# A change to a kernel

A Trainium2 kernel in raw Bass. Each change is traced through the code before it is run; then its result is given, and at the end why.

## The inputs

From the reference program:

~~~python
D_MODEL = 2048
BATCH = 1
SEQ = 256
DEPTH = 1
CTX_LEN = 256
GRID_W = 64
MIX_W = 2 * D_MODEL
SSD_W = MIX_W // 2
SSD_HEADS = 32
SSD_HEAD_DIM = SSD_W // SSD_HEADS
SSD_GROUPS = 8
SSD_STATE = 128
SSD_CHUNK = 128
CONV_W = 5
MLP_W = MIX_W - SSD_W
MLP_GROUPS = 16
MLP_GROUP_DIM = MLP_W // MLP_GROUPS
MLP_CHUNK = 128
GN = SSD_GROUPS * SSD_STATE
XBC_W = SSD_W + 2 * GN
DT_W = 2 * SSD_HEADS
IN_W = XBC_W + DT_W + SSD_W + 3 * MLP_W
EPS = 1e-6
DEPTH_2 = 2
N_EVEN = (DEPTH_2 + 1) // 2
N_ODD = DEPTH_2 // 2
A_HEAD_DIM = 64
A_HEADS = D_MODEL // 128
A_KV_HEADS = A_HEADS // 8
A_WIDTH = A_HEADS * A_HEAD_DIM
A_KV_WIDTH = A_KV_HEADS * A_HEAD_DIM
WINDOW = 128
A_BLOCK = 128
ROPE_THETA = 10000.0
B_HEAD_DIM = 128
B_HEADS = (D_MODEL // 2) // B_HEAD_DIM
B_WIDTH = B_HEADS * B_HEAD_DIM
B_CHUNK = 16
LB_FLOOR = 1e-30
C_HEAD_DIM = 128
C_HEADS = D_MODEL // C_HEAD_DIM
C_WIDTH = C_HEADS * C_HEAD_DIM
C_BLOCK = 128
EVEN_IN = sum(EVEN_SPLITS)
EVEN_MIX = A_WIDTH + B_WIDTH
def setup_inputs(seed=0):
    out = dict(first_inputs(seed))
    for name, value in second_inputs(seed + 1).items():
        if name != "x":
            out[name + "_2"] = value
    return out
def setup_inputs(seed=0):
    import zlib
    import numpy as np
    out = dict(_drawn_inputs(seed))
    spreads = {}
    factors = {'ctx': 4.622,
     'c_ctx': 4.426,
     'b_ada': 4.169,
     'g_post': 3.173,
     'conv_b': 8.0,
     'd_skip': 5.058,
     'g_ssd': 4.526,
     'g_v': 8.0,
     'b_s': 5.33,
     'g_mlp': 4.696,
     'ln_even_2': 4.652,
     'q_norm_a_2': 8.0,
     'k_norm_a_2': 8.0,
     'sinks_a_2': 7.825,
     'g_norm_b_2': 7.903,
     'ln_odd_2': 5.619}
    for name, (base, spread) in spreads.items():
        noise = np.random.default_rng([zlib.crc32(name.encode()), seed]).standard_normal(out[name].shape)
        drawn = base * np.exp(spread * noise) if base else spread * noise
        out[name] = __import__('jax').numpy.asarray(drawn.astype(out[name].dtype))
    for name, factor in factors.items():
        out[name] = (out[name] * factor).astype(out[name].dtype)
    return out
~~~

## The kernel

This version passes the check below. Parts that the changes do not touch are left out, as marked.

~~~python
import numpy as np
import concourse.bass as bass
from concourse import mybir
from contextlib import ExitStack
F32 = mybir.dt.float32
F32R = mybir.dt.float32r
ALU = mybir.AluOpType
ACT = mybir.ActivationFunctionType
AX = mybir.AxisListType
P = 128
D = 2048
KT = D // P
SEQ = 256
NT = SEQ // P
EPS = 1e-6
NCOL = 512
UPC = 8
GPC = 4
GRID_W, ROWS = 64, 4
SSD_W, HEADS, HD, GROUPS, STATE = 2048, 32, 64, 8, 128
RH = HEADS // GROUPS
GN = GROUPS * STATE
XBC_W = SSD_W + 2 * GN
# ... lines 24 to 44 left out
for _t, _rows in enumerate(VEC_TILES):
    _r = 0
# ... lines 47 to 58 left out
def constants():
# ... lines 60 to 65 left out
    parts = {
# ... lines 67 to 71 left out
    base = np.concatenate([np.asarray(parts[n]).astype(f) for n, _ in CONST], 1)
    lev = [(t == q)]
    for l in range(1, LEVELS + 1):
        s = 2 ** l
# ... lines 76 to 82 stand in the diff
    ("AK", 1, "tok", 256), ("AQ", 2, "tok", 512), ("BI", 2, "tok", 512), ("BG", 2, "tok", 512), ("AG", 2, "tok", 512),
    ("O2", 4, "tok", 512),
    ("CQ0", 1, "feat", 512), ("CK0", 1, "feat", 512), ("CV0", 1, "tok", 512),
# ... lines 86 to 103 stand in the diff
    return (q % 2) * D + (q // 2) * NCOL
PAIR0 = {"BQ0": 1, "BQ1": 1, "AQ": 1, "BI": 1, "BG": 1, "AG": 1, "O2": 1, "CQ0": 1, "CV0": 1, "CG": 1, "O3": 1}
def pair_of(ph, j):
    return (j + PAIR0.get(ph, 0)) % 2
# ... lines 108 to 115 stand in the diff
LEV0, LEV1 = 20, 38
HEAD_BEAT = 65
HGRN_BEAT = 74
TURN_BEAT = (94, 96, 98, 99, 101, 103, 105, 106)
_users = sorted([(HEAD_BEAT + 2 * h, "scores", h) for h in range(A_H)] + [(HGRN_BEAT + 2 * g, "hgrn", g) for g in range(4)]
                + [(b, "turn", x) for x, b in enumerate(TURN_BEAT)])
# ... lines 122 to 129 left out
def two_blocks_kernel(nc, ins, out):
    chunk0, c = {}, 0
    before, told = {}, {}
    uses, tells = [0] * 4, [0] * 4
    for name, n, mode, _ in PHASES:
        chunk0[name] = c
# ... lines 136 to 142 left out
    mode_of = {name: mode for name, _, mode, _ in PHASES}
    ncol_of = {name: ncol for name, _, _, ncol in PHASES}
# ... lines 145 to 153 left out
    def at(name, kb, shape, dt=F32):
        t = nc.alloc_sbuf_tensor_at(name, shape, dt, offset=base + int(kb * 1024))
        return t
    RAW = at("raw", 0, [P, 4, 2, NCOL])
    RAW6 = at("raw_first", 160, [P, 6, 2, NCOL])
    WHI = at("w_hi", 16, [P, 4, 2, NCOL], F32R)
    WLO = at("w_lo", 32, [P, 4, 2, NCOL], F32R)
    HHI = at("h_hi", 48, [P, 2, KT, SEQ], F32R)
    HLO = at("h_lo", 80, [P, 2, KT, SEQ], F32R)
# ... lines 163 to 181 left out
    ADR = at("ada_rows", 120, [P, 4, SEQ])
    SEA = at("pick_sum", 124, [P, 2, 2])
    SC = at("c_wide", 190, [P, KT, 32])
    VR = at("vec_rows", 184, [P, 4, P])
    HF = at("h_f", 186, [P, 2, 2 * SEQ])
    BT = at("bT", 112, [P, GROUPS, SEQ])
    CT = at("cT", 120, [P, GROUPS, SEQ])
# ... lines 189 to 194 stand in the diff
    XC = at("x_ctx", 184, [P, NT, 512])
    BG = at("b_grp", 188, [P, NT, 2, P])
    AW = at("dt_tmp", 120, [P, 4, 4, 64])
    A2 = at("dt_a_twice", 126, [P, NT, 2, 64])
    DTC = at("dt_cols", 124, [64, 2 * SEQ])
# ... lines 200 to 263 left out
    ACC = [nc.alloc_psum_tensor(f"acc{b}", [P, 512], F32) for b in range(4)]
    SB = [nc.alloc_psum_tensor(f"side{b}", [P, 512], F32) for b in range(4)]
    ctx = ExitStack()
    with ctx:
# ... lines 268 to 272 left out
        raw_in = [sem(f"raw_in{s}") for s in range(4)]
        ada_in, ada_used, hh_ok = [sem(f"ada_in{s}") for s in range(6)], sem("ada_used"), sem("hh_ok")
        hi_ready, lo_ready, unit_used = sem("hi_ready"), sem("lo_ready"), sem("unit_used")
        acc_done = [sem(f"acc_done{b}") for b in range(3)]
        acc_free = [sem(f"acc_free{b}") for b in range(4)]
        vec_turned, vec_ok, ada_done, ada_ok, mod_ok = sem("vec_turned"), sem("vec_ok"), sem("ada_done"), sem("ada_ok"), sem("mod_ok")
        ssq_ok, std_ok, xn_ok = sem("ssq_ok"), sem("std_ok"), sem("xn_ok")
        turned, h_ok = sem("turned"), sem("h_ok")
        act_seq, dve_seq, pool_step = sem("act_seq"), sem("dve_seq"), sem("pool_step")
        dtc_ok, dt_turned = sem("dtc_ok"), sem("dt_turned")
        z_ok, conv_ok, silu_ok, t_done, t_free = sem("z_ok"), sem("conv_ok"), sem("silu_ok"), sem("t_done"), sem("t_free")
# ... lines 284 to 308 left out
        qk_ok, cv_ok, n3_ok, z_done, ab_ok, spm_ok, sum_done, w3_ok, oc_done, oc_ok = (sem(n) for n in (
            "qk_ok", "cv_ok", "n3_ok", "z_done", "ab_ok", "spm_ok", "sum_done", "w3_ok", "oc_done", "oc_ok"))
# ... lines 311 to 317 stand in the diff
        block = ctx.enter_context(nc.Block())
        class Seq:
# ... lines 320 to 333 left out
        w_of = {
# ... lines 335 to 338 left out
        w_of = {n: w.rearrange("(t p) n -> p t n", p=P) for n, w in w_of.items()}
# ... lines 340 to 354 left out
        def split_steps(eng, one, ph, c, j, mid, evict, last=False, before_evict=3):
            n, nn = ncol_of[ph], next_ncol(ph, j)
            for u in range(3, UPC):
                one(c, u, n)
                if u in mid:
                    mid[u]()
            for u in range(before_evict):
                if not last:
                    one(c + 1, u, nn)
                if UPC + u in mid:
                    mid[UPC + u]()
            evict()
        @block.sync
        def _(sp):
            sp.dma_start(CON[:, 0:P], dram["const_a"][:, 0:P]).then_inc(con_in, 16)
            for pos, (kind, q, u) in enumerate(LOADS):
                if kind == "ada":
                    n = 8 * q + u
                    if n >= 6:
                        sp.wait_ge(ada_used, n - 5)
# ... lines 375 to 383 stand in the diff
            def load(ph, c, j, src, col, n, kt0=0, side=None):
                if not isinstance(c, int):
                    col = sp.snap(col)
                for u in range(UPC):
                    sp.wait_ge(lo_ready, c * UPC + u - 3)
                    k = (kt0 + 2 * u) % (w_of[src].shape[1])
                    sp.dma_start(RAW[:, u % 4, :, 0:n],
                                 w_of[src][:, k:k + 2, bass.ds(col, n)]).then_inc(raw_in[u % 4], 16)
                    if side is not None:
                        side(u)
            def run(ph, src, col, n=NCOL, count=None):
                cnt = count_of[ph] if count is None else count
                if cnt <= 2:
                    for j in range(cnt):
                        load(ph, chunk0[ph] + j, j, src, col + j * NCOL, n)
# ... lines 399 to 406 stand in the diff
            cV = chunk0["V"]
            load("V", cV, 0, "w_in", off + 2 * D, NCOL)
            sp.wait_ge(bg_ok, 4)
            sp.dma_start(WS[:], dram["w_s"][0].rearrange("g q k -> q g k")).then_inc(ws_in, 16)
            sp.wait_ge(st_done, 8)
            sp.dma_start(GV[:], dram["g_v"][0].partition_broadcast(P)).then_inc(gv_in, 16)
# ... lines 413 to 419 left out
            def gate_load(b):
                for n in range(32):
                    if GATE_BEAT[n] == b:
                        if n >= 3:
                            sp.wait_ge(gate_used, n - 2)
                        col = 2 * D + (n // 8) * NCOL
                        sp.dma_start(GS[:, n % 3], w_of["w_ada"][:, 2 * (n % 8):2 * (n % 8) + 2, col:col + NCOL]
                                     ).then_inc(gate_in[n % 3], 16)
            sp.wait_ge(h_turned, 8)
            for j in range(1, 8):
                if j == 2:
                    sp.dma_start(XR[:], dram["x"][0].rearrange("(t p) d -> p t d", p=P)).then_inc(xr_in, 16)
# ... lines 432 to 434 left out
            for name, at_, n in (("q_norm_a_2", 0, 64), ("k_norm_a_2", 64, 64), ("sinks_a_2", 128, 16)):
                sp.dma_start(NB[:, at_:at_ + n], dram[name][0].partition_broadcast(P)).then_inc(nb_in, 16)
            sp.dma_start(GNC[:], dram["g_norm_b_2"].rearrange("o p -> p o")).then_inc(nb_in, 16)
            sp.wait_ge(x_ok, 8)
            sp.dma_start(HM[:], dram["const_b"].rearrange("p (l q) -> p l q", l=8)).then_inc(hm_in, 16)
# ... lines 440 to 454 left out
            for j in range(4):
                sp.wait_ge(x_ok, 2 * j + 18)
                sp.dma_start(out[0].rearrange("(t p) d -> p t d", p=P)[:, :, j * NCOL:(j + 1) * NCOL],
                             X1[:, :, j * NCOL:(j + 1) * NCOL]).then_inc(stored, 16)
            sp.wait_ge(stored, 64)
        @block.tensor
# ... lines 461 to 481 stand in the diff
                        for kk in range(2):
                            kt = 2 * u + kk
                            w = (WHI[:, s, kk, b4 * P:(b4 + 1) * P], WLO[:, s, kk, b4 * P:(b4 + 1) * P])
                            h = (HHI[:, 0, kt, :], HLO[:, 0, kt, :])
                            for m, (l, r) in enumerate(passes(w, h)):
                                o = nc.tensor.matmul(ACC[b][:, (b4 % 2) * SEQ:(b4 % 2 + 1) * SEQ], l, r,
                                                     start=first and kk == 0 and m == 0 and b4 % 2 == 0,
# ... lines 489 to 502 stand in the diff
                        for kk in range(2):
                            kt = (2 * u + kk + turn) % KT
                            h = tuple(H[:, kt, t * P:(t + 1) * P] for H in left(kt0))
                            w = (WHI[:, s, kk, 0:n], WLO[:, s, kk, 0:n])
                            for m, (l, r) in enumerate(passes(h, w)):
# ... lines 508 to 516 left out
            def chunk(ph, c, j, i=0, hooks={}, kt0=0, first=True, last=True, pair=None, mode=None, turn=0, ahead={}):
                mode = mode_of[ph] if mode is None else mode
                pair = pair_of(ph, j) if pair is None else pair
                for u in range(UPC):
                    if u == 0 and first:
                        for b in banks_of(ph, mode_of[ph], j + 1 if mode == "tok2" else j):
                            n = before[ph, j][b]
                            if n or not isinstance(i, int):
                                pe.wait_ge(acc_free[b], i + n)
                    lastu = last and u == UPC - 1
                    if u in ahead:
                        ahead[u]()
                    done = unit(ph, c, u, pair, first and u == 0, lastu, kt0, mode, turn)
                    done[-1][1].then_inc(unit_used, 1)
                    if u in hooks:
                        hooks[u]()
            pe.wait_ge(con_in, 48)
            nc.tensor.transpose(SB[0][:, 0:32], VR[0:32, 0, :], con("ident", 32)[:, 0:32]).then_inc(vec_turned, 1)
            def turn_vec():
                pe.wait_ge(bc_in, 64)
                pe.wait_ge(vec_in, 16 * 12)
                pe.wait_ge(vec_ok, 1)
                for t, r in enumerate(VEC_ROWS):
                    o = nc.tensor.transpose(SB[0][:, t * P:t * P + r], VR[0:r, t, :], con("ident", r)[:, 0:r])
                o.then_inc(vec_turned, 1)
            pe.wait_ge(sc_ok, 3)
# ... lines 543 to 551 stand in the diff
                        o = nc.tensor.matmul(b[x:x + 32, 0:SEQ], SC[:, 2 * u + kk, :], RAW6[:, n % 6, kk, half * SEQ:(half + 1) * SEQ],
                                             start=u == 0, stop=u == UPC - 1, tile_position=(0, x))
# ... lines 554 to 565 stand in the diff
                if kt == 0:
                    pe.wait_ge(xn_ok, 4)
                if kt >= 4:
                    pe.wait_ge(xt_dve if kt % 2 else xt_act, kt // 2 - 1)
                for t in range(4):
# ... lines 571 to 598 stand in the diff
            def turn_x(n, cb):
                pe.wait_ge(silu_ok, n + 1)
                pe.wait_ge(t_free, n - 3)
                for t in range(4):
                    o = nc.tensor.transpose(SB[cb][:, t * P:(t + 1) * P], CV[:, cb, t * P:(t + 1) * P], con("ident"))
# ... lines 604 to 634 left out
            def turn_dt():
                pe.wait_ge(dtc_ok, 1)
                pe.wait_ge(mod_ok, 4)
# ... lines 638 to 644 stand in the diff
            chunk("B1", chunk0["B1"], 0, hooks=hk)
            X0, C0 = chunk0["X"], chunk0["C"]
            hk = {3 + cb: (lambda cb=cb: turn_ctx_b(1, cb)) for cb in range(4)}
            hk[7] = lambda: (pe.wait_ge(t_free, 8), cums())
            chunk("X", X0, 0, hooks=hk)
# ... lines 650 to 743 left out
            def gate_rows(b):
                pe.wait_ge(mod_ok, 5 + b)
# ... lines 746 to 904 left out
            chunk("O2", C2 + cc, 0, kt0=1, turn=8, hooks=beats2(cc),
                  ahead={u: (lambda u=u: pe.wait_ge(y2_lo, 2 * u + 2)) for u in range(UPC)})
# ... lines 907 to 966 left out
            chunk("O3", C3 + 16, 0, kt0=KT, hooks=beats3(16),
                  ahead={u: (lambda u=u: pe.wait_ge(y2_lo, 16 + u + 1)) for u in range(UPC)})
            for j in range(1, 4):
                chunk("O3", C3 + 16 + j, j, kt0=KT)
        @block.scalar
# ... lines 972 to 978 stand in the diff
            vec_load(act, VEC_TILES[:1], 0, "c", con_in)
            act.wait_ge(vec_turned, 1)
            act.activation(VT[:, 0, 0:32], SB[0][:, 0:32], ACT.Silu).then_inc(vec_ok, 1)
            act.wait_ge(vec_ok, 1)
            act.copy(SC[:, :, 0:2], VT[:, 0, 0:32].rearrange("p (s k) -> p k s", s=2)).then_inc(sc_ok, 1)
            def vec_out():
# ... lines 985 to 989 left out
                act.copy(VT[:, 3, 0:rest[3]], SB[0][:, 3 * P:3 * P + rest[3]]).then_inc(vec_ok, 1)
                act.copy(IDR[:], con("ident"))
                act.copy(NEGR[:], CON[:, CAT["neg_f"]:CAT["neg_f"] + 256].rearrange("p (a b) -> p a b", a=2))
            def xt_out(kt):
                act.wait_ge(turned, kt + 1)
                act.copy(XT[:, :, kt, :], ACC[kt % 4][:].rearrange("p (a t) -> p a t", a=2)).then_inc(xt_act, 1)
# ... lines 996 to 1003 left out
            def modulate(kt):
                act.wait_ge(xt_dve if kt % 2 else xt_act, kt // 2 + 1)
                act.wait_ge(mod_ok, kt // 4 + 1)
                if kt >= 2:
                    act.wait_ge(h_ok, kt - 1)
                for dst in (HF[:, kt % 2, :].rearrange("p (a t) -> p a t", a=2), HHI[:, :, kt, :]):
                    for a in range(2):
# ... lines 1011 to 1022 stand in the diff
                for b4 in range(4):
                    b = 2 * (j % 2) + b4 // 2
                    full(act, ph, j, b)
                    act.wait_ge(conv_ok, n + b4 - 3)
                    act.copy(ZB[:, b4, 0:SEQ], ACC[b][:, (b4 % 2) * SEQ:(b4 % 2 + 1) * SEQ]).then_inc(z_ok, 1)
                    if b4 % 2:
                        act.wait_ge(z_ok, n + b4 + 1)
                        act.sem_inc(acc_free[b], 1)
            def silu_b(k, cb):
# ... lines 1032 to 1034 left out
                act.activation(CV[:, cb, SEQ:], CV[:, cb, SEQ:], ACT.Silu).then_inc(silu_ok, 1)
            def silu_x(n, cb):
                act.wait_ge(conv_ok, n + 1)
                act.activation(CV[:, cb, :], CV[:, cb, :], ACT.Silu).then_inc(silu_ok, 1)
            def silu_c(k, cb):
# ... lines 1040 to 1043 left out
                act.activation(CT[:, 4 * k + cb, :], CV[:, cb, 0:SEQ], ACT.Silu).then_inc(silu_ok, 1)
# ... lines 1045 to 1050 left out
            def cum_out():
                act.wait_ge(cums_done, 1)
                s = SB[2][:, 0:128].rearrange("p (t h) -> p t h", t=NT)
                act.copy(ACS[:, 0], s).then_inc(cums_ok, 1)
# ... lines 1055 to 1057 left out
                for r0 in (0, 32, 64, 96):
                    d = r0 // 32 % 2
                    o = act.copy(ART[r0:r0 + 32, :], SB[3][r0:r0 + 32, d * 256:(d + 1) * 256])
                o.then_inc(cums_ok, 1)
            def states_out(k):
                act.wait_ge(st_done, k * 2 + 1)
                for d in range(2):
# ... lines 1065 to 1076 stand in the diff
            vec_out()
# ... lines 1078 to 1093 stand in the diff
            split_steps(act, hi, "X", X0, 0, mid, H(evict_wide, 8, X0, 0, "X", 0))
            split_steps(act, hi, "X", X0 + 1, 1, {3: cum_out, **{4 + cb: H(silu_x, 8 + cb, cb) for cb in range(4)}},
                        H(evict_wide, 12, X0 + 1, 0, "X", 1))
# ... lines 1097 to 1099 left out
                split_steps(act, hi, "X", i + (X0 + 2), 0, mid, H(evict_wide, i * 4 + 16, 0, i, "X", 2))
            mid = {4 + cb: H(silu_x, 20 + cb, cb) for cb in range(4)}
            mid[3] = H(states_out, 2)
            split_steps(act, hi, "C", C0, 0, mid, H(evict_feat, 24, "C", 0))
            mid = {4 + cb: H(silu_c, 0, cb) for cb in range(4)}
            mid[3] = H(states_out, 3)
            split_steps(act, hi, "C", C0 + 1, 1, mid, H(evict_feat, 28, "C", 1))
            def acc_wait(ph, j, b, i=0):
                full(act, ph, j, b, i, 2)
            def v_out(j):
                for t in range(NT):
# ... lines 1111 to 1116 left out
                    act.sem_inc(acc_free[b], 1)
# ... lines 1118 to 1127 left out
            def cb_out(g):
                act.wait_ge(cb_done, g + 1)
                act.copy(CBS[:], SB[2][:].rearrange("p (k q) -> p k q", k=NT)).then_inc(cbs_ok, 1)
# ... lines 1131 to 1141 left out
            def gate_out(ph, j, i=0, n=0):
                for t in range(NT):
# ... lines 1144 to 1147 left out
                    act.activation(SG[:, t], ACC[b][:], ACT.Silu).then_inc(gate_ok, 1)
                    act.wait_ge(gate_ok, k + 1)
                    act.sem_inc(acc_free[b], 1)
# ... lines 1151 to 1165 left out
            def squares(src, ok, n_ok, col, done_, n_prev=0):
                act.wait_ge(ok, n_ok)
                for t in range(NT):
                    for q in range(4):
                        if n_prev + 4 * t + q:
                            act.wait_ge(done_, n_prev + 4 * t + q)
                        act.activation(DUMP[:], src[:, t, q * NCOL:(q + 1) * NCOL], ACT.Square,
                                       accum_out=STAT[:, col + 4 * t + q:col + 4 * t + q + 1]).then_inc(done_, 1)
# ... lines 1174 to 1176 left out
            def gate_row_out(b):
                act.wait_ge(gg_done, b + 1)
                act.copy(GG[:, b * NCOL:(b + 1) * NCOL], SB[b][:]).then_inc(gg_ok, 1)
# ... lines 1180 to 1256 left out
            def bf_out(hb):
# ... lines 1258 to 1260 left out
                for y in range(2):
                    b = 2 * pair_of(ph, 0) + y
                    acc_wait(ph, 0, b)
                    half = lambda T_: T_[:, hb, 2 * y:2 * y + 2, :].rearrange("p h t -> p (h t)")
# ... lines 1265 to 1267 left out
                    act.sem_inc(acc_free[b], 1)
# ... lines 1269 to 1276 left out
            def bq_out(hb):
                ph = f"BQ{hb}"
                for y in range(2):
# ... lines 1280 to 1287 left out
                    act.sem_inc(acc_free[b], 1)
# ... lines 1289 to 1299 left out
            def att_wide(hb):
                n = hb * 9 + 8
                act.wait_ge(at_done, n + 1)
                act.copy(AT8[:, hb], SB[2 * (n % 2)][:].rearrange("p (h q) -> p h q", h=4)).then_inc(aw_ok, 1)
            def ak_out():
                for t in range(NT):
# ... lines 1306 to 1308 left out
                    act.copy(AV[:, t, :], ACC[b][:, 128:256]).then_inc(aq_ok, 1)
                    act.wait_ge(aq_ok, t + 1)
                    act.sem_inc(acc_free[b], 1)
            def tok_out(ph, j, dst, s, n):
                for t in range(NT):
                    b = 2 * pair_of(ph, j) + t
                    acc_wait(ph, j, b)
                    act.copy(dst[:, t, j * NCOL:(j + 1) * NCOL], ACC[b][:]).then_inc(s, 1)
                    act.wait_ge(s, n + t + 1)
                    act.sem_inc(acc_free[b], 1)
# ... lines 1319 to 1324 left out
            def qt_out(n):
                act.wait_ge(aq_turned, n + 1)
                dst = KTT[:] if n == 0 else QT[:, 2 * n - 2:2 * n, :]
                act.copy(dst, SB[n % 4][0:64, :].rearrange("p (h t) -> p h t", h=2)).then_inc(qt_ok, 1)
# ... lines 1329 to 1334 left out
            def pt_out(h):
# ... lines 1336 to 1338 left out
                act.copy(PT[:, h % 2], SB[2 + h % 2][:, 0:384].rearrange("p (k q) -> p k q", k=3)).then_inc(pt_ok, 1)
# ... lines 1340 to 1348 left out
            def gate2(ph, j, n):
                for t in range(NT):
# ... lines 1351 to 1354 left out
                    act.activation(SG2[:, t], ACC[b][:], ACT.Silu).then_inc(gate_ok, 1)
                    act.wait_ge(gate_ok, n + t + 17)
                    act.sem_inc(acc_free[b], 1)
# ... lines 1358 to 1420 left out
            def quad_out(q, x):
# ... lines 1422 to 1424 left out
                for y in range(2):
# ... lines 1426 to 1434 left out
                    act.sem_inc(acc_free[b], 1)
# ... lines 1436 to 1448 left out
            def gate3(j):
                for t in range(NT):
# ... lines 1451 to 1454 left out
                    act.activation(SG3[:, t], ACC[b][:], ACT.Silu).then_inc(gate_ok, 1)
                    act.wait_ge(gate_ok, 2 * j + t + 25)
                    act.sem_inc(acc_free[b], 1)
            def y3_high(x):
                act.wait_ge(y2_turned, 8 + x + 1)
                act.copy(GHI[:, 2 * x:2 * x + 2, :].rearrange("p k t -> p (k t)"),
                         SB[2 + SIDE3_USER["turn", x] % 2][:]).then_inc(y2_hi, 1)
# ... lines 1462 to 1481 left out
            for j in range(4):
                split_steps(act, hi, "O3", C3 + 16 + j, j, {u: (lambda u=u: side3(8 * (16 + j) + u)) for u in range(3, 11)},
                            nothing, last=j == 3)
        @block.vector
        def _(dve):
            seq = Seq(dve, dve_seq)
            def lo(c, u, n):
                dve.wait_ge(hi_ready, c * UPC + (u + 1))
                dve.tensor_tensor(WLO[:, u % 4, :, 0:n], RAW[:, u % 4, :, 0:n],
                                  WHI[:, u % 4, :, 0:n].bitcast(F32), ALU.subtract).then_inc(lo_ready, 1)
            dve.sem_inc(gate_free, 2)
# ... lines 1493 to 1495 left out
            dve.tensor_tensor(SEA[:], pick[:, 0, :, 0:2], pick[:, 1, :, 0:2], ALU.add).then_inc(sc_ok, 1)
            def ada_out(q):
# ... lines 1498 to 1509 stand in the diff
                seq(o)
                k = slice(4 * r, 4 * r + 4)
                for s in range(2):
                    dve.tensor_copy(MOD[:, 2 + s, k], ADAV[:, k, s])
                    o = dve.scalar_tensor_tensor(MOD[:, s, k], ADAV[:, 16 + 4 * r:20 + 4 * r, s], 1.0,
                                                 vec("g_pre", 4 * r, 4), ALU.add, ALU.mult)
                o.then_inc(mod_ok, 1)
            def xt_out(kt):
                dve.wait_ge(turned, kt + 1)
                dve.tensor_copy(XT[:, :, kt, :], ACC[kt % 4][:].rearrange("p (a t) -> p a t", a=2)).then_inc(xt_dve, 1)
# ... lines 1520 to 1535 left out
            def gate_col_out(q):
# ... lines 1537 to 1540 left out
                dve.tensor_tensor(MOD[:, 4, s_], MOD[:, 5, s_], vec("g_post", 4 * q, 4), ALU.mult).then_inc(mod_ok, 1)
# ... lines 1542 to 1567 left out
                                  ALU.mult).then_inc(xn_ok, 1)
            def halve(kt):
# ... lines 1570 to 1595 stand in the diff
                    pass
# ... lines 1597 to 1603 stand in the diff
                steps = []
                for k in (0, 1, 3, 4):
# ... lines 1606 to 1652 left out
            def cum_in():
# ... lines 1654 to 1657 left out
                                      ART[r0:r0 + 32, :].bitcast(F32), ALU.subtract)
                dve.tensor_tensor(WCX[:], WCX[:], DTV[:, 2:4], ALU.mult).then_inc(cums_ok, 1)
# ... lines 1660 to 1672 stand in the diff
            for cb in range(4):
                f = H(b_out, 4 + cb, cb)
                mid[5 + cb] = both(mid[5 + cb], f) if 5 + cb in mid else f
            split_steps(dve, lo, "X", X0, 0, mid, lambda: None)
# ... lines 1677 to 1685 left out
            split_steps(dve, lo, "X", X0 + 1, 1, mid, lambda: None)
# ... lines 1687 to 1690 left out
                split_steps(dve, lo, "X", i + (X0 + 2), 0, mid, lambda: None)
# ... lines 1692 to 1694 left out
            split_steps(dve, lo, "C", C0, 0, mid, lambda: None)
            nothing = lambda: None
            split_steps(dve, lo, "C", C0 + 1, 1, {3 + cb: H(conv, 24 + cb, 24 + cb, cb, False) for cb in range(4)}, nothing)
# ... lines 1698 to 1714 left out
            def u_out(j, i=0):
                for t in range(NT):
# ... lines 1717 to 1723 left out
                    dve.sem_inc(acc_free[b], 1)
# ... lines 1725 to 1754 left out
            def gated(dst, ph, j, n, s):
# ... lines 1756 to 1761 left out
                if s is not None:
                    dve.wait_ge(gate_free, n + 4)
                    dve.sem_inc(s, 2)
# ... lines 1765 to 1821 left out
            def o_part(r):
                for t in range(NT):
# ... lines 1824 to 1827 left out
                    if r < 3:
                        dve.tensor_copy(O[:, t, s], ACC[b][:]).then_inc(o_ok, 1)
                    else:
                        dve.wait_ge(gg_ok, 4)
                        dve.tensor_tensor(O[:, t, s], ACC[b][:], GG[:, s], ALU.mult).then_inc(o_ok, 1)
                    dve.wait_ge(o_ok, 2 * r + t + 1)
                    dve.sem_inc(acc_free[b], 1)
# ... lines 1835 to 2084 left out
                dve.tensor_tensor(flat(GLO), SB[2 + SIDE3_USER["turn", x] % 2][:], flat(GHI).bitcast(F32),
                                  ALU.subtract).then_inc(y2_lo, 1)
# ... lines 2087 to 2181 left out
~~~

## The check

Each version is built for the chip and then run in the instruction-level simulator with its race detector on. The run must end, and the outputs must be finite and agree with the reference within bounds. A version can fail by a data race, a semaphore race, a deadlock, NaN or inf, wrong values, a read of memory that it has not written, or a refusal by the build. The simulator fills memory that was never written with NaN and refuses most reads of bytes that still belong to an earlier tile.

## Change 1, to the kernel above

~~~diff
--- before.py
+++ after.py
@@ -76,7 +76,7 @@
         lev.append((t // s == q // s) & (t % s < s // 2) & (q % s >= s // 2))
     return base, np.stack(lev, 1).astype(f).reshape(P, 8 * P)
 PHASES = [
-    ("B0", 1, "wide", 512), ("DT", 1, "dt", 64), ("B1", 1, "wide", 512), ("X", 4, "wide", 512), ("C", 2, "feat", 512),
+    ("B0", 1, "wide", 512), ("BD", 1, "pair", 320), ("B1", 1, "half", 256), ("X", 4, "wide", 512), ("C", 2, "feat", 512),
     ("V", 4, "tok", 512), ("U", 4, "tok", 512), ("M", 4, "tok", 512), ("S", 4, "tok", 512),
     ("O1", 8, "tok2", 512),
     ("BF0", 1, "feat", 512), ("BQ0", 1, "feat", 512), ("BF1", 1, "feat", 512), ("BQ1", 1, "feat", 512),
@@ -86,18 +86,18 @@
     ("CR", 9, "quad", 512), ("CG", 4, "tok", 512), ("O3", 4, "tok", 512),
 ]
 PREFIX = [("ada", q, u) for q in range(2) for u in range(UPC)]
-for _r in range(3):
-    _next = [("ada", q, u) for q in (2 * _r + 2, 2 * _r + 3) for u in range(UPC)]
-    _b = [("B0", 0, 2 * _r), ("B0", 0, 2 * _r + 1)]
-    PREFIX += _next[:12] + _b[:1] + (_next[12:15] + _b[1:] + _next[15:] if _r < 2 else _next[12:] + _b[1:])
-PREFIX += [("B0", 0, 6), ("B0", 0, 7)]
-B0_AT = [PREFIX.index(("B0", 0, u)) for u in range(UPC)]
+PREFIX += [("turn", 0, kt) for kt in range(8)] + [("cols", 0, 0)] + [("turn", 0, kt) for kt in range(8, KT)]
+for _r in range(1, 4):
+    _next = [("ada", q, u) for q in (2 * _r, 2 * _r + 1) for u in range(UPC)]
+    _m = [("w", 0, 4 * _r - 4 + x) for x in range(4)]
+    PREFIX += _next[:7] + _m[:1] + _next[7:12] + _m[1:2] + _next[12:]
+    PREFIX += _m[2:3] + [("cols", _r, 0)] + _m[3:] if _r < 3 else [("cols", _r, 0)] + _m[2:]
+PREFIX += [("w", 0, m) for m in range(12, 16)]
 LOADS = [x for x in PREFIX if x[0] == "ada"]
-for _u in range(UPC):
-    LOADS.insert(B0_AT[_u] - 8, ("B0", 0, _u))
-ADA_END = [PREFIX.index(("ada", q, UPC - 1)) for q in range(8)]
-ADA_TURN_AT = [ADA_END[2 * r + 1] + 2 for r in range(3)] + [ADA_END[7]]
-TURN_AT = [14 + kt // 2 for kt in range(KT)]
+for _m in range(16):
+    _at = len([x for x in PREFIX[:PREFIX.index(("w", 0, _m))] if x[0] in ("ada", "w")])
+    LOADS.insert(_at - (6 if _m < 12 else 0), ("w", 0, _m))
+VEC_AT = 10
 GATE_BEAT = [11 + 3 * n // 2 for n in range(32)]
 GSUM_BEAT = [GATE_BEAT[8 * q + 7] for q in range(4)]
 def ada_col(q):
@@ -108,8 +108,10 @@
 def banks_of(ph, mode, j):
     if mode == "wide":
         return [0, 1, 2, 3]
-    if mode == "dt":
-        return [0]
+    if mode == "half":
+        return [0, 1]
+    if mode == "pair":
+        return []
     if mode == "tok2":
         return [] if j % 2 == 0 else [2 * (j // 2 % 2), 2 * (j // 2 % 2) + 1]
     return [2 * pair_of(ph, j), 2 * pair_of(ph, j) + 1]
@@ -189,6 +191,7 @@
     XW = at("x_w", 120, [P, 2, NT, 512])
     XH = at("x_h", 128, [P, NT, SSD_W])
     ST = at("states", 144, [P, 2, SSD_W])
+    ZB2 = at("z_more", 144, [P, 2, 512])
     BK = at("b_ctx", 160, [P, NT, GN])
     ZB = at("z_blk", 168, [P, 4, 512])
     CV = at("conv", 176, [P, 4, 512])
@@ -311,7 +314,7 @@
         stored = sem("stored")
         def full(eng, ph, j, b, i=0, step=1):
             if b == banks_of(ph, mode_of[ph], j)[-1]:
-                last = (chunk0[ph] + j + 1) * UPC
+                last = 2 * UPC - 1 if ph == "B0" else (chunk0[ph] + j + 1) * UPC
                 eng.wait_ge(unit_used, last if isinstance(i, int) and i == 0 else i * (step * UPC) + last)
             else:
                 eng.wait_ge(acc_done[b], told[ph, j][b] + 1 + i)
@@ -375,9 +378,14 @@
                     sp.dma_start(RAW6[:, n % 6], w_of["w_ada"][:, 2 * u:2 * u + 2, ada_col(q):ada_col(q) + NCOL]
                                  ).then_inc(ada_in[n % 6], 16)
                 else:
+                    k = u // 2 * 2
                     if u >= 4:
                         sp.wait_ge(lo_ready, u - 3)
-                    sp.dma_start(RAW[:, u % 4], w_of["w_in"][:, 2 * u:2 * u + 2, SSD_W:SSD_W + NCOL]).then_inc(raw_in[u % 4], 16)
+                    if u % 2:
+                        for o, col, n in ((0, SSD_W + NCOL, 256), (256, XBC_W, 64)):
+                            sp.dma_start(RAW[:, u % 4, :, o:o + n], w_of["w_in"][:, k:k + 2, col:col + n]).then_inc(raw_in[u % 4], 16)
+                    else:
+                        sp.dma_start(RAW[:, u % 4], w_of["w_in"][:, k:k + 2, SSD_W:SSD_W + NCOL]).then_inc(raw_in[u % 4], 16)
                 if pos in (3, 5):
                     sp.dma_start(XIN[:, (pos - 3) // 2], dram[("x", "ctx")[(pos - 3) // 2]][0].rearrange("(t p) d -> p t d", p=P)
                                  ).then_inc(x_in, 16)
@@ -399,8 +407,7 @@
                 else:
                     with sp.Fori(0, cnt) as j:
                         load(ph, j + chunk0[ph], j, src, j * NCOL + col, n)
-            run("DT", "w_in", XBC_W, 64)
-            run("B1", "w_in", SSD_W + NCOL)
+            run("B1", "w_in", SSD_W + NCOL + 256, 256)
             run("X", "w_in", 0)
             run("C", "w_in", SSD_W + GN)
             off = XBC_W + DT_W
@@ -461,21 +468,30 @@
         def _(pe):
             def passes(l, r):
                 return ((l[0], r[0]), (l[0], r[1]), (l[1], r[0]))
-            def unit(ph, c, u, pair, first, last, kt0=0, mode=None, turn=0):
+            def unit(ph, c, u, pair, first, last, kt0=0, mode=None, turn=0, m=None):
                 mode, n = mode_of[ph] if mode is None else mode, ncol_of.get(ph, NCOL)
-                pe.wait_ge(lo_ready, c * UPC + u + 1)
-                s = u % 4
+                pe.wait_ge(lo_ready, (c * UPC + u if m is None else m) + 1)
+                s = (u if m is None else m) % 4
                 done = []
-                if mode == "wide":
-                    for b in range(4):
+                if mode in ("wide", "half", "pair"):
+                    bank = SB[1:3] if mode == "pair" else ACC
+                    for b in range(4 if mode == "wide" else 2):
                         for kk in range(2):
                             kt = 2 * u + kk
                             w = (WHI[:, s, kk, b * P:(b + 1) * P], WLO[:, s, kk, b * P:(b + 1) * P])
                             h = (HHI[:, :, kt, :], HLO[:, :, kt, :])
-                            for m, (l, r) in enumerate(passes(w, h)):
-                                o = nc.tensor.matmul(ACC[b][:].rearrange("p (a t) -> p a t", a=2), l, r,
-                                                     start=first and kk == 0 and m == 0, stop=last and kk == 1 and m == 2)
+                            for x, (l, r) in enumerate(passes(w, h)):
+                                o = nc.tensor.matmul(bank[b][:].rearrange("p (a t) -> p a t", a=2), l, r,
+                                                     start=first and kk == 0 and x == 0, stop=last and kk == 1 and x == 2)
                         done.append((b, o))
+                    if mode == "pair":
+                        for kk in range(2):
+                            kt = 2 * u + kk
+                            w = (WHI[:, s, kk, 256:320], WLO[:, s, kk, 256:320])
+                            for x, (l, r) in enumerate(passes(w, (HHI[:, :, kt, :], HLO[:, :, kt, :]))):
+                                o = nc.tensor.matmul(SB[0][0:64, :].rearrange("p (a t) -> p a t", a=2), l, r,
+                                                     start=first and kk == 0 and x == 0, stop=last and kk == 1 and x == 2)
+                        done = [(0, o)]
                 elif mode == "feat":
                     for b4 in range(4):
                         b = 2 * pair + b4 // 2
@@ -489,14 +505,6 @@
                                                      stop=last and kk == 1 and m == 2, skip_group_check=True)
                         if b4 % 2:
                             done.append((b, o))
-                elif mode == "dt":
-                    for kk in range(2):
-                        kt = 2 * u + kk
-                        w = (WHI[:, s, kk, 0:n], WLO[:, s, kk, 0:n])
-                        for m, (l, r) in enumerate(passes(w, (HHI[:, :, kt, :], HLO[:, :, kt, :]))):
-                            o = nc.tensor.matmul(ACC[0][0:n, :].rearrange("p (a t) -> p a t", a=2), l, r,
-                                                 start=first and kk == 0 and m == 0, stop=last and kk == 1 and m == 2)
-                    done.append((0, o))
                 else:
                     for t in range(NT):
                         b = 2 * pair + t
@@ -543,9 +551,11 @@
             def ada(q, u):
                 n = 8 * q + u
                 pe.wait_ge(ada_in[n % 6], (n // 6 + 1) * 16)
-                if u == 0 and q >= 2:
-                    pe.wait_ge(ada_ok, q - 1)
-                b = SB[1 + q % 2]
+                if u == 0 and q:
+                    pe.wait_ge(ada_ok, q)
+                    if q % 2 == 0:
+                        pe.wait_ge(mod_ok, q // 2)
+                b = SB[3]
                 for kk in range(2):
                     for half in range(2):
                         x = 32 * (2 * kk + half)
@@ -554,12 +564,10 @@
                 o.then_inc(ada_used, 1)
             def ada_turn(r):
                 pe.wait_ge(ada_ok, 2 * r + 2)
-                if r:
-                    pe.wait_ge(mod_ok, r)
                 for q in (2 * r, 2 * r + 1):
                     for k in range(2):
                         b = ada_col(q) // P + k
-                        o = nc.tensor.matmul(SB[3][:, 0:64].rearrange("p (b s) -> p b s", s=2)[:, b:b + 3:2, :],
+                        o = nc.tensor.matmul(SB[3][:, 256:320].rearrange("p (b s) -> p b s", s=2)[:, b:b + 3:2, :],
                                              ADR[:, q % 4, k * P:(k + 1) * P], SEA[:], start=True, stop=True)
                 o.then_inc(ada_done, 1)
             def turn(kt):
@@ -571,28 +579,33 @@
                     o = nc.tensor.transpose(ACC[kt % 4][:, t * P:(t + 1) * P],
                                             XIN[:, t // 2, t % 2, kt * P:(kt + 1) * P], con("ident"))
                 o.then_inc(turned, 1)
-            for pos, (kind, q, u) in enumerate(PREFIX):
+            for pos, (kind, r, u) in enumerate(PREFIX):
                 if kind == "ada":
-                    ada(q, u)
+                    ada(r, u)
+                elif kind == "turn":
+                    turn(u)
+                elif kind == "cols":
+                    ada_turn(r)
                 else:
                     if u == 0:
                         pe.wait_ge(xt_act, KT // 2)
                         pe.wait_ge(xt_dve, KT // 2)
-                    pe.wait_ge(h_ok, 2 * u + 2)
-                    done = unit("B0", 0, u, 0, u == 0, u == UPC - 1)
+                    if u == 1:
+                        pe.wait_ge(vec_ok, 2)
+                    pe.wait_ge(h_ok, u // 2 * 2 + 2)
+                    done = unit("BD" if u % 2 else "B0", 0, u // 2, 0, u < 2, u >= 14, m=u)
                     done[-1][1].then_inc(unit_used, 1)
-                if pos == 10:
+                if pos == VEC_AT:
                     turn_vec()
-                if pos in ADA_TURN_AT:
-                    ada_turn(ADA_TURN_AT.index(pos))
-                for kt in range(KT):
-                    if pos == TURN_AT[kt]:
-                        turn(kt)
             def turn_ctx_b(k, cb):
                 n = 4 * k + cb
                 pe.wait_ge(silu_ok, n + 1)
                 if n >= 4:
                     pe.wait_ge(t_free, n - 3)
+                elif cb == 0:
+                    pe.wait_ge(dtc_ok, 1)
+                elif cb < 3:
+                    pe.wait_ge(z_ok, 4 + cb)
                 for t in range(NT):
                     o = nc.tensor.transpose(SB[cb][:, t * P:(t + 1) * P], CV[:, cb, SEQ + t * P:SEQ + (t + 1) * P], con("ident"))
                 o.then_inc(t_done, 1)
@@ -638,7 +651,6 @@
                 for t in range(4):
                     o = nc.tensor.transpose(SB[3][:, t * 64:(t + 1) * 64], DTC[:, t * P:(t + 1) * P], con("ident", 64)[:, 0:64])
                 o.then_inc(dt_turned, 1)
-            chunk("DT", chunk0["DT"], 0)
             hk = {3 + cb: (lambda cb=cb: turn_ctx_b(0, cb)) for cb in range(3)}
             hk[1] = turn_dt
             hk[6] = lambda: (pe.wait_ge(dtr_ok, 1), turn_ctx_b(0, 3))
@@ -972,7 +984,7 @@
         def _(act):
             seq = Seq(act, act_seq)
             def hi(c, u, n):
-                act.wait_ge(raw_in[u % 4], (c * 2 + (u // 4 + 1)) * 16)
+                act.wait_ge(raw_in[u % 4], (c * 2 + (u // 4 + 1)) * 16 + (u % 2) * 64)
                 if not (isinstance(c, int) and c * UPC + u < 4):
                     act.wait_ge(unit_used, c * UPC + (u - 3))
                 act.copy(WHI[:, u % 4, :, 0:n], RAW[:, u % 4, :, 0:n]).then_inc(hi_ready, 1)
@@ -1011,12 +1023,17 @@
                         o = act.activation(dst[:, a], XT[:, a, kt, :], ACT.Identity, scale=MOD[:, a, kt:kt + 1],
                                            bias=MOD[:, 2 + a, kt:kt + 1])
                 o.then_inc(hh_ok, 1)
+            def evict_pair():
+                act.wait_ge(unit_used, 2 * UPC)
+                for b in range(2):
+                    act.copy(ZB2[:, b, :], SB[1 + b][:]).then_inc(z_ok, 1)
+                act.copy(DTC[:], SB[0][0:64, :]).then_inc(dtc_ok, 1)
             def evict_wide(n, c, i=0, ph="B0", j=0):
-                for b in range(4):
+                for b in banks_of(ph, mode_of[ph], j):
                     full(act, ph, j, b, i)
                     if not (isinstance(n, int) and n == 0):
                         act.wait_ge(conv_ok, n + b - 3)
-                    act.copy(ZB[:, b, :], ACC[b][:]).then_inc(z_ok, 1)
+                    act.copy(ZB[:, b + 2 if ph == "B1" else b, :], ACC[b][:]).then_inc(z_ok, 1)
                     act.wait_ge(z_ok, n + b + 1)
                     act.sem_inc(acc_free[b], 1)
             def evict_feat(n, ph, j):
@@ -1065,12 +1082,13 @@
                     act.wait_ge(st_done, k * 2 + d + 1)
                     act.copy(ST[:, d, bass.ds(k * 512, 512)], SB[d][:]).then_inc(st_free, 1)
             H = lambda f, *a: (lambda: f(*a))
-            def dt_evict():
-                full(act, "DT", 0, 0)
-                act.copy(DTC[:], ACC[0][0:64, :]).then_inc(dtc_ok, 1)
-                act.wait_ge(dtc_ok, 1)
-                act.sem_inc(acc_free[0], 1)
-            c1 = chunk0["DT"]
+            def first_hi(m):
+                act.wait_ge(raw_in[m % 4], (m // 4 + 1) * (32 if m % 2 else 16))
+                if m >= 4:
+                    act.wait_ge(unit_used, m - 3)
+                n = 320 if m % 2 else NCOL
+                act.copy(WHI[:, m % 4, :, 0:n], RAW[:, m % 4, :, 0:n]).then_inc(hi_ready, 1)
+            c1 = chunk0["B1"]
             for t in range(4):
                 squares_in(t)
             root_in()
@@ -1078,16 +1096,17 @@
             for kt in range(0, KT, 2):
                 xt_out(kt)
             for r in range(4):
-                hi(0, 2 * r, NCOL)
-                hi(0, 2 * r + 1, NCOL)
-                for kt in range(4 * r, 4 * r + 4):
-                    modulate(kt)
+                for x in (0, 2):
+                    modulate(4 * r + x)
+                    modulate(4 * r + x + 1)
+                    first_hi(4 * r + x)
+                    first_hi(4 * r + x + 1)
+            evict_wide(0, 0)
+            evict_pair()
             for u in range(3):
-                hi(c1, u, ncol_of["DT"])
-            evict_wide(0, 0)
-            split_steps(act, hi, "DT", c1, 0, {}, dt_evict)
-            split_steps(act, hi, "B1", c1 + 1, 0, {4 + cb: H(silu_b, 0, cb) for cb in range(4)},
-                        H(evict_wide, 4, c1 + 1, 0, "B1", 0))
+                hi(c1, u, ncol_of["B1"])
+            split_steps(act, hi, "B1", c1, 0, {4 + cb: H(silu_b, 0, cb) for cb in range(4)},
+                        H(evict_wide, 6, c1, 0, "B1", 0))
             X0, C0 = chunk0["X"], chunk0["C"]
             mid = {4 + cb: H(silu_b, 1, cb) for cb in range(4)}
             mid[3] = dt_exp
@@ -1498,12 +1517,12 @@
                 dve.wait_ge(ada_used, 8 * q + 8)
                 if q >= 4:
                     dve.wait_ge(ada_done, q // 2 - 1)
-                dve.tensor_copy(ADR[:, q % 4, :], SB[1 + q % 2][:, 0:SEQ]).then_inc(ada_ok, 1)
+                dve.tensor_copy(ADR[:, q % 4, :], SB[3][:, 0:SEQ]).then_inc(ada_ok, 1)
             def mod(r):
                 dve.wait_ge(ada_done, r + 1)
                 if r == 0:
                     dve.wait_ge(vec_ok, 2)
-                parts = SB[3][:, 0:64].rearrange("p (b s) -> p b s", s=2)
+                parts = SB[3][:, 256:320].rearrange("p (b s) -> p b s", s=2)
                 for b in (4 * r, 16 + 4 * r):
                     o = dve.tensor_tensor(ADAV[:, b:b + 4], parts[:, b:b + 4],
                                           VT[:, 1, b:b + 4].unsqueeze(2).to_broadcast([P, 4, 2]), ALU.add)
@@ -1570,26 +1589,35 @@
                 dve.wait_ge(hh_ok, kt + 1)
                 f = HF[:, kt % 2, :].rearrange("p (a t) -> p a t", a=2)
                 dve.tensor_tensor(HLO[:, :, kt, :], f, HHI[:, :, kt, :].bitcast(F32), ALU.subtract).then_inc(h_ok, 1)
-            c1 = chunk0["DT"]
             mean_in()
             for t in range(4):
                 norm_in(t)
-            for kt in range(1, KT, 2):
+            ada_out(0)
+            ada_out(1)
+            for kt in range(1, 8, 2):
                 xt_out(kt)
-                if kt == 1:
-                    ada_out(0)
-                    ada_out(1)
+            mod(0)
+            for kt in range(9, KT, 2):
+                xt_out(kt)
+            def first_lo(m):
+                lo(m // UPC, m % UPC, 320 if m % 2 else NCOL)
             for r in range(4):
-                if r:
-                    ada_out(2 * r)
-                    ada_out(2 * r + 1)
-                lo(0, 2 * r, NCOL)
-                lo(0, 2 * r + 1, NCOL)
-                mod(r)
-                for kt in range(4 * r, 4 * r + 4):
-                    halve(kt)
+                halve(4 * r)
+                halve(4 * r + 1)
+                first_lo(4 * r)
+                if r < 3:
+                    ada_out(2 * r + 2)
+                first_lo(4 * r + 1)
+                halve(4 * r + 2)
+                halve(4 * r + 3)
+                first_lo(4 * r + 2)
+                if r < 3:
+                    ada_out(2 * r + 3)
+                    mod(r + 1)
+                first_lo(4 * r + 3)
+            c1 = chunk0["B1"]
             for u in range(3):
-                lo(c1, u, ncol_of["DT"])
+                lo(c1, u, ncol_of["B1"])
             def conv(n, blk, cb, ctx=True):
                 dve.wait_ge(z_ok, n + 1)
                 if isinstance(n, int) and n < 4:
@@ -1597,7 +1625,7 @@
                 else:
                     dve.wait_ge(t_done, n - 3) if not (isinstance(n, int) and n >= 24) else None
                 w = lambda k: (VT[:, 2, bass.ds(blk + 32 * k, 1)] if k < 4 else VT[:, 3, bass.ds(blk, 1)])
-                z, v = ZB[:, cb, :], CV[:, cb, :]
+                z, v = ZB2[:, cb, :] if isinstance(n, int) and n in (4, 5) else ZB[:, cb, :], CV[:, cb, :]
                 end = 512 if ctx else SEQ
                 seq(dve.tensor_scalar(v[:, 0:end], z[:, 0:end], w(2), VT[:, 1, bass.ds(blk + 48, 1)], ALU.mult, ALU.add))
                 xr = lambda a: a[:, 0:SEQ].rearrange("p (r w) -> p r w", w=GRID_W)
@@ -1660,13 +1688,12 @@
                 dve.wait_ge(cums_ok, 6)
             H = lambda f, *a: (lambda: f(*a))
             both = lambda *fs: (lambda: [f() for f in fs])
-            split_steps(dve, lo, "DT", c1, 0, {}, lambda: None)
             mid = {3 + cb: H(conv, cb, 16 + cb, cb) for cb in range(4)}
             mid[3] = both(dt_bias, mid[3])
             for cb in range(4):
                 f = H(b_out, cb, cb)
                 mid[5 + cb] = both(mid[5 + cb], f) if 5 + cb in mid else f
-            split_steps(dve, lo, "B1", c1 + 1, 0, mid, lambda: None)
+            split_steps(dve, lo, "B1", c1, 0, mid, lambda: None)
             X0, C0 = chunk0["X"], chunk0["C"]
             mid = {3 + cb: H(conv, 4 + cb, 20 + cb, cb) for cb in range(4)}
             mid[4] = both(mid[4], dt_soft)
~~~

### Trace

1. Hunks in order.
- PHASES: "DT" becomes "BD" (pair, 320) and B1 becomes (half, 256). Chunk numbers stay B0=0, BD=1, B1=2, X=3.
- PREFIX and LOADS are rebuilt with "turn", "cols" and 16 "w" entries. VEC_AT=10.
- `banks_of`: half gives [0,1], pair gives [].
- ZB2 is added at 144 KiB, 4 KiB long.
- `full`: B0's last bank waits for 15.
- sync: w loads go to RAW slot m%4; an odd m uses two DMAs. B1 loads 256 columns.
- `unit`: modes half and pair (SB[1], SB[2], SB[0][0:64]), with slot and wait by m.
- `ada` and `ada_turn` move to SB[3], columns 0:256 and 256:320, with changed waits.
- The PE prefix loop changes; `turn_ctx_b` gains waits.
- ACT: the `hi` formula, `evict_pair`, `evict_wide`, `first_hi`, and the order.
- DVE: `ada_out`, `mod`, the order, `first_lo`, and ZB2 in `conv`.

2. Do the columns and the raw_in counts agree? B0 covers SSD_W..+512, BD covers SSD_W+512..+768 plus 64 at XBC_W, and B1 covers SSD_W+768..+1024. These go to conv calls 0-3, 4-5 and 6-7. An even slot gets four loads, 64 in all; an odd slot gets eight DMAs, 128. `first_hi(15)` waits 4*32=128. B1 with c=2, u=0 waits (4+1)*16=80=64+16; u=1 waits 80+64=144=128+16. Both are full totals of everything issued up to that point, so the rule that only a full DMA count means landed data holds.

3. Slot reuse. Load m≥4 waits `lo_ready, u - 3`, which is lo of m-4. `first_hi(4)` waits unit_used 1. `first_lo(m)` calls `lo(m//8, m%8)`, which waits hi_ready m+1 and uses slot m%4. B1's hi(2,0) waits unit_used 13, which is unit m=12, the last user of slot 0. Unit m waits lo_ready m+1. All consistent.

4. Can the LOADS order deadlock? The w entries land at indices 17, 23, 28, 29, 37, 43, 48, 49, 57, 63, 68, 69, 76..79.
- First trip: w0 sits before ada 17, with no wait.
- Middle: w7 at 49 waits lo_ready 4, that is lo(3), which follows `mod(1)`, which needs cols 1 and ada up to 31. The 42 ada loads before it (n≤41) include those. Load 41 needs ada_used 36; PE reaches n=35 after w2, cols 1 and w3, whose loads are at 28 and 29.
- w8 at 57 follows ada 48, which needs ada_used 43. PE passes w4 (index 37) and n=39 on the way.
- w9 follows ada 53 (ada_used 48), past w5 at index 43. lo(5) sits behind `ada_out(4)`, needing n≤39, which PE does before w5.
- Last: w12 follows all ada and waits lo_ready 9. lo(9), behind `ada_out(6)`, needs n≤55, all loaded.
No cycle appears.

5. Start of the run. `ada(1,0)` now waits ada_ok 1, and DVE runs `mean_in` and `norm_in` before `ada_out(0)`. Does ACT hang on turn_vec at position 10 before supplying those? ACT runs `squares_in`, `root_in` and only then `vec_out`. XIN loads leave at positions 3 and 5, before any ada_used wait. So norm_in is fed first. The vector loads in omitted lines cannot be judged, but turn_vec keeps its position. PE then does turns 0..7 and cols 0; DVE's `mod(0)` follows xt_out 7. Turn 8 and later need xt counts already reachable.

6. Sharing SB[3]. ada_turn has `start=True`, and the Trainium skill's PSUM page says this clears the bits of the whole bank in every quadrant written. Would that break an open ada group? cols r stands after both ada groups of its round and waits `ada_ok, 2 * r + 2`, so both are copied out. ada(2r,0) then waits `mod_ok` r, so DVE has read 256:320 before TensorE writes the bank again. ada(odd,0) waits for the copy of the even one. Clearing leaves data in place, and mod(r) reads only round r's columns. The removed `if r: mod_ok` wait is covered by ada(2r,0). ADR slot q%4 is still guarded by ada_done. This suspicion is closed by the place of cols r after both ada groups, its wait `ada_ok, 2 * r + 2` and the two waits at `u == 0`.

7. Pair banks. SB[0] held the vector transposes; u==1 waits `vec_ok, 2`, whose second increment is on the last copy out of SB[0]. SB[1] and SB[2] have no earlier writer in the printed code. Each bank gets `start` on m=1 (u<2) and `stop` on m=15. `done = [(0, o)]` leaves the final SB[0] matmul for unit_used; matmuls complete in program order, so 16 covers all three banks. `evict_pair` waits 2*UPC=16.

8. B0 and B1 evictions. m=14 is the 15th unit, so `full` at 15 covers ACC[3]; banks 0..2 use acc_done. The increments at the end of `unit` lie in omitted lines, but `done` keeps its form for wide. Half gives two entries, so acc_done[0] is told again and bank 1 waits 24. acc_free: B1 waits 1 on banks 0 and 1; X then needs 2,2,1,1 by use, which is what the evictions give. The counting lines are omitted, but an empty bank list already occurs for tok2.

9. z_ok order: 1-4 from B0, 5-6 from ZB2, 7-8 from B1 into ZB[2] and ZB[3]. B1's b=0 with n=6 waits conv_ok 3, so conv 2 has finished with ZB[2]. conv 4 and 5 pick ZB2, conv 6 and 7 pick ZB[2], ZB[3]. X's n=8 waits conv_ok 5 and up. All increments are ACT's, in order.

10. SB reuse in B1 hooks: cb=0 waits dtc_ok, cb=1 waits z_ok 5 (SB[1] copied), cb=2 waits z_ok 6. turn_dt on SB[3] waits mod_ok 4, and cb=3 waits dtr_ok. DVE's dt_bias needs the u=1 hook; ACT has done evict_pair and hi 0..2 by then, so it moves.

11. New SBUF bytes. ZB2 is 144-148, inside ST and above XH's end at 144. Whichever early input tile sits there is in omitted lines. PE turns and DVE norms precede unit 16, which ACT waits for. ST's write follows st_done, long after conv 5. DTC (124-126) overlaps SEA, whose last reader is cols 3, before unit 10.

12. HHI and HLO: unit m waits `h_ok, u // 2 * 2 + 2`; m=10 needs 12, given after halve(11). modulate(4) needs mod_ok 2, reached after lo(2), whose hi ACT already issued. No stall.

13. No fault was found. The riskiest access is ada_turn clearing SB[3], closed by `pe.wait_ge(ada_ok, 2 * r + 2)` and the mod_ok wait. The remaining doubt lies in omitted lines, mainly the early owner of 144 KiB. The forecast is a pass.

Verdict before the run: it passes the check (chance of passing: 82 in 100).

### Result

The version passed the check. It also gave the right result on a Trainium2 chip.

## Why change 1 passed

A near version deadlocked:

~~~text
DeadlockException: Deadlock detected!
simulate(): machine quiescent with 38 timeline(s) still parked — deadlock:
  Core 0: DVE waits for PE, PE waits for SP, SP waits for DVE.
  The program has branches, so an instruction said to be still to come may never run.
  Core 0: DVE is stuck at I-16601 (EventSemaphore, just before kernel.py:1520): ada_used (Sem123) is 58 and must be >= 64. PE I-2196 (Matmult, kernel.py:562) would add 1, 
~~~

From that version to this one:

~~~diff
--- before.py
+++ after.py
@@ -97,5 +97,5 @@
 for _m in range(16):
     _at = len([x for x in PREFIX[:PREFIX.index(("w", 0, _m))] if x[0] in ("ada", "w")])
-    LOADS.insert(_at - 6, ("w", 0, _m))
+    LOADS.insert(_at - (6 if _m < 12 else 0), ("w", 0, _m))
 VEC_AT = 10
 GATE_BEAT = [11 + 3 * n // 2 for n in range(32)]
~~~

The tight place is the load order on the sync queue. `LOADS.insert(_at - (6 if _m < 12 else 0), ("w", 0, _m))` puts w12 to w15 at indices 76..79, behind every ada load.

With `_at - 6` they land at 70..73. Twelve w entries and 58 ada loads (n = 0..57) precede index 70, so ada loads 58..63 sit behind w15. Before its DMA, w15 runs `sp.wait_ge(lo_ready, u - 3)` with u = 15, which is `lo_ready` 12, given by lo(11). In the last trip of DVE's round loop that reaches it, r = 2, `ada_out(2 * r + 3)` and `mod(r + 1)` come before `first_lo(4 * r + 3)`. `ada_out(7)` waits `ada_used` 8*7+8 = 64.

The message agrees: `ada_used` is 58 and must be 64, and the cycle is DVE on PE, PE on SP, SP on DVE. The part printed here, which is cut off, does not name the SP instruction; the code leaves only the w15 wait, since w12, w13 and w14 need only `lo_ready` 9, 10 and 11, all ahead of `ada_out(7)`.

The passing order lets SP issue ada 58..63 first. Their own wait, `n - 5`, reaches at most 58. The rule comes from the code: one in-order SP stream must not put a wait ahead of loads its producer needs.

The trace in hindsight. The forecast was right, and step 4 looked at the deciding place, but only partly.

Step 4 is false at "waits lo_ready 9. lo(9), behind `ada_out(6)`": `lo_ready` 9 is given by lo(8); lo(9) gives 10, which w13 needs. It stopped at w12 and never ran w15, which needs `lo_ready` 12 from lo(11), behind `ada_out(7)` and so all 64 ada units. That was the one `lo_ready` wait of the w loads that the near version could not meet. Its phrase "w12 follows all ada" is the fact that protects it.

Step 13 called the SB[3] clearing riskiest; the near run shows the load order was.

Step 8 leaned on omitted counting lines and step 11 left the early owner of 144 KiB open; the pass settles both for the simulator.

To carry over. When loads of two streams are merged on one in-order queue, run the last entry of each stream, not only the first of its group: find which increment meets its wait, and check that this producer needs no load queued behind it.
